# A change to a kernel

A Trainium2 kernel in raw Bass. Each change is traced through the code before it is run; then its result is given, and at the end why.

## The inputs

From the reference program:

~~~python
D_MODEL = 1024
BATCH = 1
SEQ = 1024
DEPTH = 2
DEC_BATCH = 8
DEC_SEQ = 1
PAST_LEN = 256
PAGE_SIZE = 128
MLSTM_HEADS = 4
MLSTM_DV = D_MODEL // 2 // MLSTM_HEADS
MLSTM_DK = MLSTM_DV // 2
MLSTM_CHUNK = 128
FOX_HEADS = 8
FOX_DH = D_MODEL // 2 // FOX_HEADS
Q_BLOCK = 128
RWKV_DH = 64
RWKV_HEADS = D_MODEL // RWKV_DH
RWKV_DECAY_RANK = 64
RWKV_A_RANK = 64
RWKV_G_RANK = 128
FFN_HIDDEN = -(-8 * D_MODEL // (3 * 256)) * 256
EPS = 1e-6
GN_EPS = 64e-5
IN_SIZES = (MLSTM_HEADS * MLSTM_DK, MLSTM_HEADS * MLSTM_DK, MLSTM_HEADS * MLSTM_DV, MLSTM_HEADS * MLSTM_DV,
            MLSTM_HEADS, MLSTM_HEADS, FOX_HEADS * FOX_DH, FOX_HEADS * FOX_DH, FOX_HEADS * FOX_DH, FOX_HEADS)
IN_COLS = sum(IN_SIZES)
MIX_WIDTH = MLSTM_HEADS * MLSTM_DV + FOX_HEADS * FOX_DH
kernel_name = 'mlstm_fox_rwkv7_hybrid_step'
~~~

The reference program's inputs, by name, type and shape:

~~~text
x_prompt: float32 [1, 1024, 1024]
x_sample: float32 [8, 1, 1024]
cache_fox_k: float32 [1, 20, 128, 8, 64]
cache_fox_v: float32 [1, 20, 128, 8, 64]
cache_fox_lf: float32 [1, 20, 128, 8]
state_mlstm_c: float32 [1, 8, 4, 64, 128]
state_mlstm_n: float32 [1, 8, 4, 64]
state_mlstm_m: float32 [1, 8, 4]
state_rwkv_s: float32 [1, 8, 16, 64, 64]
state_rwkv_shift: float32 [1, 8, 1024]
page_table: int32 [8, 2]
norm_g: float32 [2, 4, 1024]
hyb_w_in: float32 [1, 1024, 3088]
mlstm_i_bias: float32 [1, 4]
mlstm_f_bias: float32 [1, 4]
mlstm_out_g: float32 [1, 512]
fox_f_bias: float32 [1, 8]
hyb_w_out: float32 [1, 1024, 1024]
rwkv_mix: float32 [1, 6, 1024]
rwkv_w_r: float32 [1, 1024, 1024]
rwkv_w_k: float32 [1, 1024, 1024]
rwkv_w_v: float32 [1, 1024, 1024]
rwkv_w_o: float32 [1, 1024, 1024]
rwkv_w0: float32 [1, 1024]
rwkv_w1: float32 [1, 1024, 64]
rwkv_w2: float32 [1, 64, 1024]
rwkv_a0: float32 [1, 1024]
rwkv_a1: float32 [1, 1024, 64]
rwkv_a2: float32 [1, 64, 1024]
rwkv_g1: float32 [1, 1024, 128]
rwkv_g2: float32 [1, 128, 1024]
rwkv_k_k: float32 [1, 1024]
rwkv_k_a: float32 [1, 1024]
rwkv_r_k: float32 [1, 16, 64]
rwkv_ln_w: float32 [1, 1024]
rwkv_ln_b: float32 [1, 1024]
ffn_w_gate: float32 [2, 1024, 2816]
ffn_w_up: float32 [2, 1024, 2816]
ffn_w_down: float32 [2, 2816, 1024]
~~~

## The kernel

This version passes the check below. Parts that the changes do not touch are left out, as marked.

~~~python
import math
from contextlib import ExitStack
import numpy as np
import concourse.bass as bass
from concourse import mybir
F32 = mybir.dt.float32
F32R = mybir.dt.float32r
I32 = mybir.dt.int32
ALU = mybir.AluOpType
ACT = mybir.ActivationFunctionType
AX = mybir.AxisListType
P = 128
D = 1024
TP = 1024
NS = 8
T = TP + NS
KT = D // P
NCH = 3
CH = T // NCH
NT = TP // P
# ... lines 21 to 28 left out
FH, DH = 8, 64
# ... lines 30 to 32 left out
START = 1
LN2 = math.log(2.0)
class Steps:
    def __init__(self, sem, names):
        self.sem, self.names = sem, list(names)
# ... lines 38 to 41 left out
    def chain(self, eng, ins, name, n=None):
        ins.then_inc(self.sem, 1)
        eng.wait_ge(self.sem, (self[name] if n is None else self.of(name, n)) + START)
class Order:
    def __init__(self, sem, names, ahead, first, end, items):
        self.sem, self.value, self.done = sem, {}, 0
# ... lines 48 to 57 left out
def decoder_step(nc, io):
    with ExitStack() as ctx:
# ... lines 60 to 68 left out
        def sem(name):
            sems.append(ctx.enter_context(nc.semaphore(name)))
            return sems[-1]
        def start(eng, part):
            for s in sems[part::5]:
                eng.sem_inc(s, START)
        def dram(name, shape):
            return nc.dram_tensor(name, shape, F32, kind="Internal").ap()
        ident = sb("ident", [P, P])
        ones = sb("ones", [P, P])
        base_xT = take(KT * T * 4)
        xT = nc.alloc_sbuf_tensor_at("xT", [P, KT, T], F32, offset=base_xT)
# ... lines 81 to 106 left out
        gains = vecs[:, 0:64].rearrange("p (n k) -> p n k", k=KT)
        def vec(name, k):
            return vecs[:, VEC[name] + k:VEC[name] + k + 1]
        ROW = T * 4
        act_hi = at("hl", "act_hi", [P, KT, T], 0, F32R)
        act_lo = at("hl", "act_lo", [P, KT, T], KT * ROW, F32R)
        oT = at("o", "oT", [P, KT, T], 0)
# ... lines 114 to 116 left out
        hf = at("s", "hf", [P, 2, T], 0)
        acc = at("s", "acc", [P, T], 2 * ROW)
        sg = at("s", "sg", [P, T], 2 * ROW)
        rstd = at("s", "rstd", [P, T], 3 * ROW)
        lnv = at("s", "lnv", [P, T], 4 * ROW)
        stage = at("s", "stage", [P, 2, T], 3 * ROW)
        PS = ctx.enter_context(nc.psum_tensor("PS", [P, 8, 512], F32))
# ... lines 124 to 136 left out
        sq_ready, sq_used, ss_ready, ln_ready, rstd_ready = (
            sem(s) for s in ("sq_ready", "sq_used", "ss_ready", "ln_ready", "rstd_ready"))
        x_ready = sem("x_ready")
# ... lines 140 to 166 left out
        def setup_gpsimd(pool):
            pool.memset(w_raw[:, :, :, :], 0.0).then_inc(setup_done, 1)
            pool.memset(ident[:, :], 0.0).then_inc(setup_done, 1)
# ... lines 170 to 198 left out
        def load_x_tensor(pe):
            pe.wait_ge(setup_done, 8 + START)
            for t in range(NT):
                pe.wait_ge(x_loaded[t * XP // NT], 16 + START)
                for half in range(2):
                    if t >= 2:
                        pe.wait_ge(xt_free[half], t - 1 + START)
# ... lines 206 to 208 left out
                    mm.then_inc(xt_full[half], 1)
# ... lines 210 to 219 left out
            nc.tensor.transpose(PS[:, 5, P:172], vec_in[0:44, 1, :], ident[0:44, 0:44]).then_inc(vec_full, 1)
# ... lines 221 to 233 left out
        def load_x_scalar(act):
# ... lines 235 to 241 left out
            for t in range(NT):
# ... lines 243 to 249 left out
                x_copy(nc.scalar.copy, 0, t).then_inc(xt_free[0], 1)
# ... lines 251 to 255 left out
            nc.scalar.copy(xT[:, :, TP:T], PS[:, 0, 0:KT * NS].rearrange("p (k n) -> p k n", k=KT)).then_inc(xt_free[0], 1)
# ... lines 257 to 259 left out
            nc.scalar.activation(rstd[:, :], lnv[:, :], ACT.Exp, scale=-0.5).then_inc(rstd_ready, 1)
# ... lines 261 to 269 left out
        def sum_ready(eng, n):
            if n in SUMMED_ON_TENSOR:
                eng.wait_ge(sq_used, KT * n + START)
            else:
                eng.wait_ge(ss_ready, sum(x not in SUMMED_ON_TENSOR for x in range(1, n + 1)) + START)
# ... lines 275 to 281 left out
        def rstd_scalar(act, n):
            nc.scalar.preload_act_table_set("natural_log_exp_and_others")
            sum_ready(act, n)
            nc.scalar.activation(chunks(lnv[:, :]), banks(0), ACT.Ln, bias=EPS_C, scale=1.0 / D).then_inc(ln_ready, 1)
            act.wait_ge(ln_ready, n + START)
            nc.scalar.activation(rstd[:, :], lnv[:, :], ACT.Exp, scale=-0.5).then_inc(rstd_ready, 1)
# ... lines 288 to 292 left out
        def sum_vector(dve, n, k):
# ... lines 294 to 297 left out
            else:
                dve.wait_ge(sq_used, g + START)
                nc.vector.tensor_tensor(acc[:, :], acc[:, :], sq[:, k % 2, :], ALU.add).then_inc(sq_used, 1)
# ... lines 301 to 303 left out
        def stats_tensor(pe, n):
            if n in SUMMED_ON_TENSOR:
                pe.wait_ge(ln_ready, n - 1 + START)
# ... lines 307 to 329 left out
        def split_scalar(act, r):
            for k in range(KT):
                act.wait_ge(hf_ready, KT * made(r) + k + 1 + START)
                nc.scalar.copy(act_hi[:, k, :], hf[:, k % 2, :]).then_inc(hi_ready, 1)
        def normed(dve, n):
            dve.wait_ge(rstd_ready, n + 1 + START)
# ... lines 336 to 339 left out
        def add_normed_vector(dve, n, m):
            dve.wait_ge(rstd_ready, n + 1 + START)
            if n == 5:
                dve.wait_ge(x_back, 16 + START)
            for k in range(KT + 1):
                if k < KT:
                    if k >= 2:
                        dve.wait_ge(x_ready, KT * m + k - 1 + START)
                    nc.vector.scalar_tensor_tensor(hf[:, k % 2, :], oT[:, k, :], gains[:, n, k:k + 1], rstd[:, :],
                                                   ALU.mult, ALU.mult).then_inc(add_t, 1)
                if k >= 1:
                    dve.wait_ge(add_t, KT * m + k + START)
                    nc.vector.tensor_tensor(xT[:, k - 1, :], xT[:, k - 1, :], hf[:, (k - 1) % 2, :],
                                            ALU.add).then_inc(x_ready, 1)
        def load_w(sp, u, k, src, dst=None):
# ... lines 355 to 384 left out
        def load_pairs(sp, name, pairs, w, c0=0, k_off=0):
# ... lines 386 to 398 left out
        def keep_scalar(act, name, n, r):
            act.wait_ge(act_ready, KT * (r + 1) + START)
            for j in range(KT):
# ... lines 402 to 405 left out
                nc.scalar.copy(chunks(oT[:, j, :]), banks(u)).then_inc(psum_free[u], 1)
# ... lines 407 to 444 left out
        def ffn_scalar(act, l, n):
            k0, k1 = plan[f"ffn{l}"]
            h0 = l * HT
            def body(g, count):
                with act.Fori(0, count) as i:
# ... lines 450 to 453 left out
                    nc.scalar.copy(hid_hi[:, bass.ds(i, 1), :], hf[:, 0:1, :]).then_inc(hid_hi_ready, 1)
# ... lines 455 to 460 left out
        def ffn_vector(dve, l, m, norm):
# ... lines 462 to 464 left out
            nc.vector.memset(oT[:, :, :], 0.0).then_inc(o_zero, 1)
            dve.wait_ge(o_zero, l + 1 + START)
            def body(g, n):
                with dve.Fori(0, n) as i:
                    dve.wait_ge(psum_free[0], g * 8 + (i + (k0 + 1)) + START)
                    dve.wait_ge(psum_full[1], g * 8 + (i + (k1 + 1)) + START)
                    nc.vector.tensor_tensor(chunks(hf[:, 0, :]), banks(1), chunks(sg[:, :]), ALU.mult).then_inc(psum_free[1], 1)
# ... lines 472 to 476 left out
                with dve.Fori(0, KT // 2) as i:
                    for u, k in ((0, k0), (1, k1)):
                        dve.wait_ge(psum_full[u], g * 8 + (i + (k + n + 1)) + START)
                        tile = oT[:, bass.ds(2 * i + u, 1), :].rearrange("p o (c n) -> p (o c) n", c=NCH)
                        nc.vector.tensor_tensor(tile, banks(u), tile, ALU.add).then_inc(psum_free[u], 1)
            ffn_groups(dve, body)
            for j in range(KT):
                dve.wait_ge(psum_full[j % 2], HGROUPS * 8 + (k0, k1)[j % 2] + HREST + j // 2 + 1 + START)
                nc.vector.tensor_tensor(chunks(oT[:, j, :]), banks(j % 2), chunks(oT[:, j, :]), ALU.add).then_inc(psum_free[j % 2], 1)
# ... lines 486 to 495 left out
        cols = at("o", "cols", [P, NT, 96], 4096)
# ... lines 497 to 544 left out
        def gates_cols_tensor(pe):
# ... lines 546 to 551 left out
            nc.tensor.transpose(PS[0:NS, 7, 384:384 + FH], g_ff[:, TP:T], ident[0:FH, 0:FH]).then_inc(cols_full, 1)
        def gates_scalar(act):
# ... lines 554 to 558 left out
            nc.scalar.copy(row(g_ff[:, :]), PS[64:64 + FH, 0:3, 0:CH]).then_inc(psum_free[0], 1)
# ... lines 560 to 612 left out
        def proj_stored(eng, *tiles):
            for u in range(2):
                last = [t for t in tiles if t % 2 == u]
                if last:
                    eng.wait_ge(stored[u], 16 * (max(last) // 2 + 1) + START)
# ... lines 618 to 696 left out
        def ml_free(eng, name):
            r = MT.names.index(name)
            if r >= 2 and "." not in MT.names[r - 2]:
                owner = EV if MT.names[r - 2] in EV.names else EA
                eng.wait_ge(owner.sem, owner[MT.names[r - 2]] + START)
            elif r >= 2:
# ... lines 703 to 705 left out
                eng.wait_ge(owner.sem, owner[kept] + START)
            else:
                eng.wait_ge(cols_done, 3 + START)
# ... lines 709 to 749 left out
        def sample_tensor(pe, x):
# ... lines 751 to 765 left out
            if x == 30:
                ml_free(pe, "HM")
                pe.wait_ge(EV.sem, EV["hn"] + START)
                nc.tensor.transpose(PS[:, ml_bank("HM"), 0:BH], d_hn[:, :], ident[0:BH, 0:BH]).then_inc(MT.sem, 1)
        def sample_scalar(act, x):
            if x in (2, 3, 4):
                act.wait_ge(MT.sem, MT[f"X{x - 2}"] + START)
                nc.scalar.copy(d_tm1[:, 512 * (x - 2):512 * (x - 1)], PS[0:NS, ml_bank(f"X{x - 2}"), :]).then_inc(EA.sem, 1)
            if x == 12:
                act.wait_ge(MT.sem, MT["REP"] + START)
                nc.scalar.copy(d_rep[:, :], PS[:, ml_bank("REP"), 0:DV + 3]).then_inc(EA.sem, 1)
# ... lines 777 to 786 left out
        def sample_vector(dve, x):
            c = lambda ins, name: EV.chain(dve, ins, name)
            tt, ts, stt = nc.vector.tensor_tensor, nc.vector.tensor_scalar, nc.vector.scalar_tensor_tensor
# ... lines 790 to 862 left out
        def hybrid_gpsimd(pool):
# ... lines 864 to 867 left out
            for g in range(SLOTS):
# ... lines 869 to 876 left out
                for n, s in heads_at(g):
                    if s == 0:
# ... lines 879 to 881 left out
                        nc.gpsimd.tensor_tensor(ml_e[:, :, :], by(ml_M[:, :]), mask_st[:, :].rearrange("p (o n) -> p o n", o=1).broadcast_to([P, NT, P]),
                                                ALU.add).then_inc(MP.sem, 1)
# ... lines 884 to 956 left out
        def hybrid_scalar(act):
            for g in range(SLOTS):
# ... lines 959 to 961 left out
                for n, s in heads_at(g)[::-1]:
                    if s in (0, 1):
# ... lines 964 to 966 left out
                        nc.scalar.copy(ml_va[:, 4 * s:4 * s + 4, 0:DV], PS[:, ml_bank(f"V{s}.{n}"), :].rearrange("p (c n) -> p c n", c=4)).then_inc(MA.sem, 1)
# ... lines 968 to 978 left out
                    if s in (11, 12, 13):
# ... lines 980 to 982 left out
                        nc.scalar.copy(ml_num[:, a:b, :].rearrange("p c n -> p (c n)"), PS[:, ml_bank(f"N{j}.{n}"), 0:AV * (b - a)]).then_inc(MA.sem, 1)
# ... lines 984 to 1002 left out
        def hybrid_vector(dve):
# ... lines 1004 to 1007 left out
            for g in range(SLOTS):
                for n, s in heads_at(g):
# ... lines 1010 to 1019 left out
                    if s in (7, 8, 9):
# ... lines 1021 to 1024 left out
                        for i, c in enumerate(range(*C_GROUPS[j])):
                            if c:
                                dve.wait_ge(MV.sem, MV[f"c{c - 1}.{n}"] + START)
                            stt(ml_c[:, c + 1, 0:AV], ml_c[:, c, 0:AV], ml_wi[:, P * c + P - 1:P * c + P],
                                PS[0:DK, ml_bank(f"C{j}.{n}"), AV * i:AV * i + AV], ALU.mult, ALU.add).then_inc(MV.sem, 1)
# ... lines 1030 to 1113 left out
        def ring_free(eng, name):
            r = ring.index(name)
            if r >= 2:
                owner = FV if ring[r - 2] in FV.names else FA
                eng.wait_ge(owner.sem, owner[ring[r - 2]] + START)
# ... lines 1119 to 1332 left out
        def fox_scalar(act):
            def keep_kv(p, n, h):
# ... lines 1335 to 1344 left out
                nc.scalar.copy(dst[:, 4 * h:4 * h + 4, :].rearrange("p c d -> p (c d)"), PS[:, ring_bank(name), :]).then_inc(FA.sem, 1)
# ... lines 1346 to 1354 left out
            def keep_turned(j, e, c, n):
# ... lines 1356 to 1359 left out
                nc.scalar.copy(fx_pt[j % 2][:, e, c:c + n, :].rearrange("p c n -> p (c n)"), PS[:, ring_bank(name), 0:P * n]).then_inc(FA.sem, 1)
            def sample(j):
                if j == 3:
                    act.wait_ge(d_out, 64 + START)
                    for i in range(3):
                        act.wait_ge(FT.sem, FT[f"DX{i}"] + START)
                        nc.scalar.copy(d_tm[:, 512 * i:512 * i + 512], PS[0:NS, ring_bank(f"DX{i}"), :]).then_inc(FA.sem, 1)
# ... lines 1367 to 1369 left out
                if j == 26:
                    act.wait_ge(FT.sem, FT["DP"] + START)
                    nc.scalar.copy(d_pt[:, :, :].rearrange("p n b -> p (n b)"), PS[:, ring_bank("DP"), 0:2 * BF]).then_inc(FA.sem, 1)
                if j in (28, 31):
# ... lines 1374 to 1376 left out
                    for e in range(2):
                        nc.scalar.copy(d_of[64 * e:64 * e + 64, :, 4 * h:4 * h + 4], out[64 * e:64 * e + 64, :, 4 * h:4 * h + 4, e]).then_inc(FA.sem, 1)
# ... lines 1379 to 1382 left out
            for j in range(FSTEPS + 1):
# ... lines 1384 to 1392 left out
                if j and j % 4 == 0:
# ... lines 1394 to 1397 left out
                    nc.scalar.copy(fx_rb[:, :], PS[:, ring_bank(f"R{i}"), :]).then_inc(FA.sem, 1)
# ... lines 1399 to 1402 left out
        def fox_vector(dve):
            reduce = nc.vector.tensor_tensor_reduce
            def least(j, e):
# ... lines 1406 to 1415 left out
                if b:
                    reduce(out[:, 0:w], both[:, 0:w], fx_F[x][:, e, 0:w], 1.0, 3.0e38, ALU.add, ALU.min, fx_part[:, j, e:e + 1]).then_inc(FV.sem, 1)
                    dve.wait_ge(FV.sem, FV[f"part{j}.{e}"] + START)
                    first = fx_part[:, j, e:e + 1]
                reduce(out[:, w:w + P], both[:, w:w + P], fx_Fd[x][:, e, b, :], 1.0, first, ALU.add, ALU.min, fx_min[:, j, e:e + 1]).then_inc(FV.sem, 1)
            def sample(j):
                c = lambda ins, name: FV.chain(dve, ins, name)
                tt, ts, stt = nc.vector.tensor_tensor, nc.vector.tensor_scalar, nc.vector.scalar_tensor_tensor
# ... lines 1424 to 1437 left out
                if j == 25:
                    dve.wait_ge(FA.sem, FA["dexp"] + START)
                    c(nc.vector.reciprocal(d_inv[:, :], d_sumw[:, :]), "dinv")
                    c(ts(d_pr[:, :], d_pr[:, :], d_inv[:, :], None, ALU.mult), "dpr")
                if j == 27:
                    dve.wait_ge(d_wself_in, 16 + START)
                    for x in range(4):
                        c(tt(d_w2[:, x, :, :], ident[0:NS, 0:NS].rearrange("p (b o) -> p b o", o=1).broadcast_to([NS, NS, 2]),
                             d_wself[:, 2 * x:2 * x + 2].rearrange("p (o e) -> p o e", o=1).broadcast_to([NS, NS, 2]), ALU.mult), f"dw{x}")
                i = j - FIRST_PAGE
                if 0 <= i < NP:
# ... lines 1449 to 1452 left out
                    c(nc.vector.tensor_reduce(d_sc[:, p, FH * b:FH * b + FH], d_kq[:, :].rearrange("p (h d) -> p h d", h=FH), AX.X, ALU.add), f"sc{i}")
# ... lines 1454 to 1480 left out
        def mix_sync(sp, n, src, pieces):
            for i in pieces:
                sp.dma_start(oT[:, 2 * i:2 * i + 2, :], src.rearrange("(k p) t -> p k t", p=P)[:, 2 * i:2 * i + 2, :]).then_inc(mix_in[i], 16)
        def mix_split_scalar(act, r, n):
            for k in range(KT):
                act.wait_ge(mix_in[k // 2], 16 * n + 16 + START)
                nc.scalar.copy(act_hi[:, k, :], oT[:, k, :]).then_inc(hi_ready, 1)
        def mix_split_vector(dve, r, n):
            for k in range(KT):
                dve.wait_ge(mix_in[k // 2], 16 * n + 16 + START)
                dve.wait_ge(hi_ready, KT * r + k + 1 + START)
                nc.vector.tensor_tensor(act_lo[:, k, :], oT[:, k, :], act_hi[:, k, :].bitcast(F32), ALU.subtract).then_inc(act_ready, 1)
# ... lines 1493 to 1502 left out
        RW = {n: i * D for i, n in enumerate("rkvsag")}
# ... lines 1504 to 1510 left out
        lora_hi, lora_lo = (nc.alloc_sbuf_tensor_at(n, [P, T], F32R, offset=base_xT + i * ROW) for i, n in enumerate(("lora_hi", "lora_lo")))
        NZ = 4
        g2_hi, g2_lo = (nc.alloc_sbuf_tensor_at(n, [P, KT, P], F32R, offset=base_xT + (2 + i) * ROW) for i, n in enumerate(("g2_hi", "g2_lo")))
# ... lines 1514 to 1518 left out
        LORA = (("w", "wa", slice(0, 64), ACT.Tanh, "s"), ("a", "wa", slice(64, 128), ACT.Copy, "a"),
                ("g", "g", slice(0, 128), ACT.Sigmoid, "g"))
# ... lines 1521 to 1524 left out
        def act_free(eng, n, k):
            name = (LORA[n][1] if n < 3 else MIXES[n][0])
            if n == 0 and k == KT - 1:
                eng.wait_ge(lora_full, 1 + START)
            elif k == KT - 1:
                u, count = (0, 1) if n < 3 else (1, 4)
                eng.wait_ge(psum_full[u], plan[f"a_{name}"][u] + count + START)
            else:
                eng.wait_ge(act_used, (KT - 1) * (n + (n >= 3)) + k + 1 + START)
# ... lines 1534 to 1536 left out
        def shift_tensor(pe):
            pe.wait_ge(sh_loaded, 16 + START)
            for k in range(KT):
                mm = nc.tensor.transpose(PS[:, 6, NS * k:NS * k + NS], sh_in[:, P * k:P * k + P], ident[0:NS, 0:NS])
            mm.then_inc(sh_turned, 1)
            pe.wait_ge(xx_ready, 3 + START)
            for k in range(KT):
                mm = nc.tensor.transpose(PS[0:NS + 1, 6 + k // 4, P * (k % 4):P * (k % 4) + P], oT[:, k, TP - 1:T], ident[:, :])
            mm.then_inc(sh_full, 1)
        def shift_vector(dve):
            dve.wait_ge(rstd_ready, 5 + START)
            for k in range(KT):
                mm = nc.vector.scalar_tensor_tensor(oT[:, k, :], xT[:, k, :], gains[:, 4, k:k + 1], rstd[:, :], ALU.mult, ALU.mult)
# ... lines 1550 to 1552 left out
            nc.vector.tensor_tensor(xx[:, :, 1:TP], oT[:, :, 0:TP - 1], oT[:, :, 1:TP], ALU.subtract).then_inc(xx_ready, 1)
            nc.vector.tensor_scalar(xx[:, :, 0:1], oT[:, :, 0:1], -1.0, None, ALU.mult).then_inc(xx_ready, 1)
            dve.wait_ge(sh_turned, 1 + START)
            nc.vector.tensor_tensor(xx[:, :, TP:T], PS[:, 6, 0:KT * NS].rearrange("p (k n) -> p k n", k=KT),
                                    oT[:, :, TP:T], ALU.subtract).then_inc(xx_ready, 1)
            dve.wait_ge(xx_ready, 3 + START)
        def shift_scalar(act):
            act.wait_ge(sh_full, 1 + START)
            act.wait_ge(sq_used, KT * 4 + START)
            nc.scalar.copy(sh_out[:, :].rearrange("p (b n) -> p b n", b=2), PS[0:NS + 1, 6:8, :]).then_inc(sh_kept, 1)
# ... lines 1563 to 1565 left out
        def mixes_sync(sp):
# ... lines 1567 to 1574 left out
            sp.wait_ge(x_ready, 2 * KT + START)
            for i, rows in enumerate((slice(0, 4), slice(4, KT))):
                sp.dma_start(xkeep[:, rows.start * T:rows.stop * T], xT[:, rows, :].rearrange("p k t -> p (k t)")).then_inc(x_kept[i], 16)
# ... lines 1578 to 1610 left out
        def mixes_tensor(pe):
            def tile(n, u, k, full, also=lambda kt: None):
                pe.wait_ge(w_split[u], k + 1 + START)
                pe.wait_ge(psum_free[u], k + START)
                for kt in range(KT):
                    pe.wait_ge(act_ready, KT * (R0 + n) + kt + 1 + START)
                    for part, (w, x) in enumerate(((w_hi, act_hi), (w_hi, act_lo), (w_lo, act_hi))):
# ... lines 1618 to 1622 left out
            def second(n, j):
# ... lines 1624 to 1634 left out
                for part, (w, x) in enumerate(((hi, lora_hi), (hi, lora_lo), (lo, lora_hi))):
# ... lines 1636 to 1664 left out
        def mixes_scalar(act):
            def hi(n, ks):
                for k in ks:
# ... lines 1668 to 1670 left out
                    nc.scalar.copy(act_hi[:, k, :], hf[:, k % 2, :]).then_inc(hi_ready, 1)
            def first(n):
# ... lines 1673 to 1681 left out
                done, count = (lora_free, 1) if n == 0 else (psum_free[0], k0 + 1)
                nc.scalar.activation(chunks(lora[:, :])[rows], PS[rows, 0:3, 0:CH], func).then_inc(done, 1)
                act.wait_ge(done, count + START)
            def rounded(n):
# ... lines 1686 to 1691 left out
                nc.scalar.copy(lora_hi[rows, :], lora[rows, :]).then_inc(lora_hi_ready, 1)
            def keep(n, j):
# ... lines 1694 to 1701 left out
                if m == "g":
                    ins = nc.scalar.copy(dst, banks(1))
# ... lines 1704 to 1711 left out
            def store(n, u, i, k, row):
                act.wait_ge(psum_full[u], k + i + 1 + START)
                act.wait_ge(stored[u], (i + (S0 + 4 * (n - 3))) * 16 + START)
                nc.scalar.copy(chunks(stage[:, u, :]), banks(u)).then_inc(psum_free[u], 1)
# ... lines 1716 to 1753 left out
        def mixes_vector(dve):
            h0, a0 = KT * made(R0), KT * R0
            for g in range(KT * len(MIXES) + 1):
                if g < KT * len(MIXES):
# ... lines 1758 to 1760 left out
                    nc.vector.scalar_tensor_tensor(hf[:, k % 2, :], xx[:, k, :], vec("rwkv_mix", KT * i + k), oT[:, k, :],
                                                   ALU.mult, ALU.add).then_inc(hf_ready, 1)
                if g == 4 * KT + 1:
                    masks_vector(dve)
                if g >= 1:
# ... lines 1766 to 1770 left out
                    nc.vector.tensor_tensor(act_lo[:, k, :], hf[:, k % 2, :], act_hi[:, k, :].bitcast(F32), ALU.subtract).then_inc(act_ready, 1)
# ... lines 1772 to 1782 left out
        half = lambda e: slice(DH * e, DH * e + DH)
        arenas = {"xT": [base_xT, base_xT + KT * ROW], "regions": [base["hl"], base["s"] + 3 * ROW], "weights": [slots["w_hi"], slots["w_lo"] + 2 * KT * P * 4]}
# ... lines 1785 to 1791 left out
        for n in "rksavg":
            free_at[n] = arenas["xT"][0]
            f_in[n] = room(f"f_{n}", [P, 2, GP, P], "xT")
# ... lines 1795 to 1808 left out
        m_reset = room("m_reset", [P, GP, P], "xT")
        m_strict, m_incl, m_bd64, m_cen, m_bd32 = (room(f"m_{n}", [P, P], "xT") for n in ("strict", "incl", "bd64", "cen", "bd32"))
        m_lev, m_ic = room("m_lev", [P, 5, 32], "xT"), room("m_ic", [P, 32], "xT")
        c_mid, c_dm, c_D = room("c_mid", [P, 4, GP]), room("c_dm", [P, GP]), room("c_D", [P, 2, GP])
        c_oka = room("c_oka", [P, 8], "xT")
# ... lines 1814 to 1816 left out
        z_all = room("z_all", [P, len(EN), 8, NS], "xT")
# ... lines 1818 to 1827 left out
        R = {n: e_all[:, i, :] for i, n in enumerate(EN)}
# ... lines 1829 to 1831 left out
        s_kept = [buf[half(0), :, :, :].rearrange("v e q k -> v (e q k)") for buf in (q_rhs, q_u)]
        d_bd = {m: nc.alloc_sbuf_tensor_at(f"d_bd{m}", [P, P], F32, offset=free_at["v"] + 2048 + 512 * i) for i, m in enumerate((2, 4, 8, 16))}
        d_lev = {m: nc.alloc_sbuf_tensor_at(f"d_lev{m}", [P, P], F32, offset=free_at["g"] + 512 * i) for i, m in enumerate((1, 2, 4, 8, 16))}
        d_bd[1], d_bd[32], d_bd[64] = ident, m_bd32, m_bd64
# ... lines 1836 to 1849 left out
        quad = lambda i: slice(32 * i, 32 * i + 32)
# ... lines 1851 to 1942 left out
        def masks_vector(dve):
            tt, ts = nc.vector.tensor_tensor, nc.vector.tensor_scalar
            dve.wait_ge(GM.sem, GM["reset"] + START)
            VM.chain(dve, nc.vector.tensor_reduce(m_ic[:, :], ident[:, :].rearrange("p (q n) -> p n q", q=4), AX.X, ALU.add), "i0")
            for l, m in enumerate((1, 2, 4, 8, 16)):
                VM.chain(dve, nc.vector.tensor_reduce(m_lev[:, l, :], d_lev[m][:, :].rearrange("p (q n) -> p n q", q=4), AX.X, ALU.add), f"l{l}")
            VM.chain(dve, tt(m_cen[:, :], m_cen[:, :], ident[:, :], ALU.add), "cen")
            VM.chain(dve, ts(c_oka[:, :], vecs[:, VEC["rwkv_k_a"]:VEC["rwkv_k_a"] + 8], -1.0, 1.0, ALU.mult, ALU.add), "oka")
        def scan_gpsimd(pool):
# ... lines 1952 to 1956 left out
            for k in range(-2, ITEMS + 1):
# ... lines 1958 to 1988 left out
                if 0 <= o:
# ... lines 1990 to 1992 left out
                    tt(q_o[:, o % 2, :, :], q_y[:, :, :], f_f[:, o % 4, :, :], ALU.mult).then_inc(BG.sem, BG.turn("be", o))
                    pool.wait_ge(BG.sem, BG.of("be", o))
                    tt(q_o[:, o % 2, :, :], q_o[:, o % 2, :, :], f_e[:, o % 4, :, :], ALU.add).then_inc(BG.sem, BG.turn("o", o))
# ... lines 1996 to 2003 left out
                if s < ITEMS:
# ... lines 2005 to 2008 left out
                    tt(bv, bv, per_pair("rwkv_ln_b", g), ALU.add).then_inc(BG.sem, BG.turn("ea", s))
# ... lines 2010 to 2013 left out
        def scan_tensor(pe):
            mm = nc.tensor.matmul
            def turn(src):
                for q in range(GP):
                    ins = nc.tensor.transpose(PS[:, 4, P * q:P * q + P], src[:, q, :], ident[:, :])
# ... lines 2019 to 2021 left out
            def scores(b, left, right):
                for q in range(GP):
                    for e in range(2):
                        ins = mm(PS[:, b + e, P * q:P * q + P], left[half(e), q, :], right[half(e), q, :], start=True, stop=True)
# ... lines 2026 to 2040 left out
            for k in range(-2, ITEMS + 1):
# ... lines 2042 to 2046 left out
                if live_n:
# ... lines 2048 to 2055 left out
                    for q in range(GP):
                        for e in range(2):
                            ins = mm(PS[:, 6 + e, DH * q:DH * q + DH], f_A[half(e), x, q, :], S[half(e), q, :],
# ... lines 2059 to 2088 left out
                if live_n:
                    pe.wait_ge(BA.sem, BA.of("tK", n))
                    for q in range(GP):
                        for e in range(2):
                            col = slice(P * q + DH * e, P * q + DH * e + DH)
                            mm(PS[half(e), 7, DH * q:DH * q + DH], t_K[:, x, col], t_V[:, n % 3, col], start=(q == 0), stop=False, skip_group_check=True)
# ... lines 2095 to 2102 left out
                if live_n:
                    pe.wait_ge(BV.sem, BV.of("u", n))
                    pe.wait_ge(BA.sem, BA.of("tB", n))
                    for q in range(GP):
                        for e in range(2):
                            col = slice(P * q + DH * e, P * q + DH * e + DH)
                            ins = mm(PS[half(e), 7, DH * q:DH * q + DH], t_B[:, x, col], q_u[:, e, q, :], start=False, stop=True, skip_group_check=True)
# ... lines 2110 to 2120 left out
                if live_n:
# ... lines 2122 to 2124 left out
                    for q in range(GP):
                        for e in range(2):
                            mm(PS[half(e), 5, P * q:P * q + P], t_V[:, n % 3, P * q + DH * e:P * q + DH * e + DH], g_RK[:, x, GP * e + q, :],
# ... lines 2128 to 2137 left out
                if live_n:
                    for q in range(GP):
                        for e in range(2):
                            mm(PS[half(e), 5, P * q:P * q + P], S[half(e), q, :], f_R[half(e), n % 3, q, :], start=False, stop=False, skip_group_check=True)
# ... lines 2142 to 2148 left out
                if live_n:
                    for q in range(GP):
                        for e in range(2):
                            ins = mm(PS[half(e), 5, P * q:P * q + P], q_u[:, e, q, :], g_RB[:, x, GP * e + q, :], start=False, stop=True, skip_group_check=True)
# ... lines 2153 to 2168 left out
                if live_i:
                    pe.wait_ge(BA.sem, BA.of("w21", i))
                    pe.wait_ge(BG.sem, BG.of("xad", i))
                    for h in range(GH):
                        ins = mm(PS[half(1), 2, DH * h:DH * h + DH], g_N[half(0), i % 2, h, DH:P], i_Xa[half(0), h, :], start=True, stop=True)
# ... lines 2174 to 2181 left out
                if live_i:
                    pe.wait_ge(BA.sem, BA.of("t64", i))
                    pe.wait_ge(BG.sem, BG.of("diag", i))
                    for h in range(GH):
                        ins = mm(PS[half(0), 3, DH * h:DH * h + DH], i_T64[half(1), h, :], i_XT[half(1), h, DH:P], start=True, stop=True)
# ... lines 2187 to 2207 left out
            for g in range(NG):
                for q in range(GP):
                    ins = nc.tensor.transpose(PS[0:DH, 6 + g, P * q:P * q + P], q_S[:, g, NT % 2, q, :], ident[:, :])
                ins.then_inc(SC["s_turned"], 1)
        def scan_scalar(act):
# ... lines 2213 to 2215 left out
            for k in range(-2, ITEMS + 1):
# ... lines 2217 to 2219 left out
                def keep_T(m):
                    of = s if m == 2 else i
                    act.wait_ge(BP.sem, BP.of(f"pT{m}", of))
                    nc.scalar.copy(wide(i_T[:, :, :]), PS[:, 2, 0:32 * GH]).then_inc(BA.sem, BA.turn(f"t{m}", of))
# ... lines 2224 to 2281 left out
                if live_s:
                    act.wait_ge(BP.sem, BP.of("ptV", s))
                    nc.scalar.copy(t_V[:, s % 3, :], PS[:, 4, :]).then_inc(BA.sem, BA.turn("tV", s))
# ... lines 2285 to 2287 left out
                    for b in range(4):
                        ins = nc.scalar.copy(i_nc[quad(b), :, :], two_banks(0)[quad(b), :, quad(b)])
                    ins.then_inc(BA.sem, BA.turn("nc", s))
                    nc.scalar.copy(g_N[:, x, :, :], two_banks(0)).then_inc(BA.sem, BA.turn("n", s))
                if live_i:
                    act.wait_ge(BP.sem, BP.of("pT32", i))
                    nc.scalar.copy(wide(i_T[:, :, :]), PS[:, 2, 0:32 * GH]).then_inc(BA.sem, BA.turn("t32", i))
                if live_s:
                    act.wait_ge(BP.sem, BP.of("ptB", s))
                    nc.scalar.copy(t_B[:, x, :], PS[:, 4, :]).then_inc(BA.sem, BA.turn("tB", s))
                if live_i:
                    act.wait_ge(BP.sem, BP.of("pX32", i))
                    act.wait_ge(BG.sem, BG.of("diag", i))
                    nc.scalar.copy(i_Xa[quad(1), :, quad(0)], PS[quad(1), 3, 0:32 * GH].rearrange("p (h t) -> p h t", t=32)).then_inc(BA.sem, BA.turn("w21", i))
                    for b in (0, 2):
                        ins = nc.scalar.copy(i_XT[quad(b), :, quad(b + 1)], PS[quad(b), 3, 32 * GH:64 * GH].rearrange("p (h t) -> p h t", t=32))
                    ins.then_inc(BA.sem, BA.turn("x21", i))
                    act.wait_ge(BP.sem, BP.of("pT64", i))
                    nc.scalar.copy(wide(i_T64[half(1), :, :]), PS[half(1), 2, :]).then_inc(BA.sem, BA.turn("t64", i))
                if live_n:
                    act.wait_ge(BP.sem, BP.of("pY", n))
                    if live_o:
                        act.wait_ge(BG.sem, BG.of("be", o))
                    nc.scalar.copy(q_y[:, :, :], bank(5)).then_inc(BA.sem, BA.turn("y", n))
                if live_s:
                    act.wait_ge(in_b[s % 2], 32 * (s // 2 + 1) + START)
                    if s >= 4:
                        act.wait_ge(BG.sem, BG.of("be", s - 4))
# ... lines 2316 to 2319 left out
                    nc.scalar.copy(t_K[:, x, :], PS[:, 4, :]).then_inc(BA.sem, BA.turn("tK", s))
                    keep_T(2)
                    act.wait_ge(BP.sem, BP.of("pRK", s))
                    nc.scalar.copy(g_RK[:, x, :, :], two_banks(0)).then_inc(BA.sem, BA.turn("rkc", s))
            for g in range(NG):
                act.wait_ge(SC["s_turned"], g + 1 + START)
                nc.scalar.copy(s_kept[g], PS[0:DH, 6 + g, :]).then_inc(SC["s_copied"], 1)
        def sample_update(dve, j):
# ... lines 2328 to 2331 left out
            rows = slice(VR * v, VR * v + VR)
# ... lines 2333 to 2342 left out
            if o == 1:
                c(nc.vector.tensor_reduce(e_sa[:, rows], t, AX.X, ALU.add), "sa")
# ... lines 2345 to 2352 left out
            if o == 6:
                c(tt(S, S, t, ALU.add), "s2")
            if o == 7:
                c(tt(t, S, by_k(R["r"]), ALU.mult), "tr")
            if o == 8:
                c(nc.vector.tensor_reduce(e_y[:, rows], t, AX.X, ALU.add), "y")
        def sample_mean(dve):
            c = lambda ins, name: QV.chain(dve, ins, name)
            c(nc.vector.tensor_reduce(e_mu[:, :], e_y[:, :], AX.X, ALU.add), "mu1")
            c(nc.vector.tensor_scalar(e_mu[:, :], e_mu[:, :], 1.0 / DH, None, ALU.mult), "mu2")
            c(nc.vector.tensor_scalar(e_y[:, :], e_y[:, :], e_mu[:, :], None, ALU.subtract), "yc")
        def sample_norm(dve):
# ... lines 2365 to 2368 left out
            c(nc.vector.scalar_tensor_tensor(e_y[:, :], e_y[:, :], e_rs[:, :], R["l"], ALU.mult, ALU.add), "yb")
            c(tt(e_y[:, :], e_y[:, :], R["e"], ALU.add), "ye")
            c(tt(e_y[:, :], e_y[:, :], R["g"], ALU.mult), "yg")
            c(nc.vector.transpose(e_yt[:, :], e_y[:, :]), "yt")
        def scan_vector(dve):
            tt, ts, stt = nc.vector.tensor_tensor, nc.vector.tensor_scalar, nc.vector.scalar_tensor_tensor
            column = lambda ap: ap.rearrange("p (q o) -> p q o", o=1)
            dve.wait_ge(SC["region"], 1 + START)
            for k in range(-2, ITEMS + 1):
# ... lines 2378 to 2382 left out
                def add_X(m):
                    dve.wait_ge(BP.sem, BP.of(f"pX{m}", i))
                    X, XT = (wide(i_X[:, i % 2, w, :, :]) for w in range(2))
                    tt(X, PS[:, 3, 0:32 * GH], X, ALU.add).then_inc(BV.sem, BV.turn(f"xs{m}", i))
                    dve.wait_ge(BV.sem, BV.of(f"xs{m}", i))
                    nc.vector.transpose(XT, X).then_inc(BV.sem, BV.turn(f"x{m}", i))
                if live_s:
# ... lines 2390 to 2392 left out
                    nc.vector.tensor_tensor_scan(wide(f_cs[:, :, :]), wide(m_reset[:, :, :]), wide(f_in["s"][:, x, :, :]), 0.0, ALU.mult, ALU.add).then_inc(BV.sem, BV.turn("cs", s))
                    dve.wait_ge(BV.sem, BV.of("cs", s))
                    ts(column(c_mid[:, s % 4, :]), f_cs[:, :, P - 1:P], 0.5, None, ALU.mult).then_inc(BV.sem, BV.turn("mid", s))
                    dve.wait_ge(BV.sem, BV.of("mid", s))
                    tt(f_cs[:, :, :], f_cs[:, :, :], column(c_mid[:, s % 4, :]).broadcast_to([P, GP, P]), ALU.subtract).then_inc(BV.sem, BV.turn("cc", s))
                if live_n:
                    if n:
                        dve.wait_ge(BA.sem, BA.of("D", n - 1))
                    if live_s:
                        tt(c_dm[:, :], c_mid[:, n % 4, :], c_mid[:, s % 4, :], ALU.add).then_inc(BV.sem, BV.turn("dm", n))
                    else:
                        nc.vector.tensor_copy(c_dm[:, :], c_mid[:, n % 4, :]).then_inc(BV.sem, BV.turn("dm", n))
                if k == -1:
# ... lines 2406 to 2409 left out
                    ZV.chain(dve, stt(z_kp[:, :, :], z_kp[:, :, :], 1.0, z_in["k"][:, :, :], ALU.add, ALU.mult), "kp")
                if k == 1:
                    dve.wait_ge(ZT.sem, ZT["ss"] + START)
                    ts(z_ns[:, :, :], PS[:, 4, 0:8 * NS].rearrange("p (k t) -> p k t", t=NS), 1e-24, None, ALU.max).then_inc(ZV.sem, 1)
# ... lines 2414 to 2435 left out
                if live_s:
                    dve.wait_ge(BP.sem, BP.of("pkk", s))
                    ts(f_ns[:, :, :], bank(4), 1e-24, None, ALU.max).then_inc(BV.sem, BV.turn("ss", s))
# ... lines 2439 to 2458 left out
                if live_n:
# ... lines 2460 to 2462 left out
                    tt(new, PS[:, 7, 0:DH * GP].rearrange("p (q v) -> p q v", v=DH), q_S[:, gn, cn % 2, :, :], ALU.add).then_inc(BV.sem, BV.turn("st", n))
# ... lines 2464 to 2478 left out
                if live_s:
# ... lines 2480 to 2483 left out
                    tt(i_X[:, x, 1, :, :], i_C[:, 0, :, :], every(m_ic, GH), ALU.add).then_inc(BV.sem, BV.turn("xi", s))
                    dve.wait_ge(BV.sem, BV.of("xi", s))
                    nc.vector.transpose(wide(i_X[:, x, 0, :, :]), wide(i_X[:, x, 1, :, :])).then_inc(BV.sem, BV.turn("xt", s))
                    dve.wait_ge(BP.sem, BP.of("pAK", s))
                    tt(g_AK[:, x, :, :], two_banks(0), every(m_strict, GH), ALU.mult).then_inc(BV.sem, BV.turn("ak", s))
                piece(6)
                piece(7)
                if live_s:
                    dve.wait_ge(BP.sem, BP.of("pbon", s))
                    if s >= 4:
                        dve.wait_ge(BG.sem, BG.of("o", s - 4))
                    tt(f_e[:, s % 4, :, :], bank(4), f_in["v"][:, x, :, :], ALU.mult).then_inc(BV.sem, BV.turn("bv", s))
                    dve.wait_ge(BP.sem, BP.of("pRB", s))
                    tt(g_RB[:, x, :, :], two_banks(0), every(m_incl, GH), ALU.mult).then_inc(BV.sem, BV.turn("rb", s))
                if live_i:
                    dve.wait_ge(BP.sem, BP.of("pX64", i))
                    nc.vector.tensor_copy(i_XT[half(0), :, DH:P], PS[half(0), 3, :].rearrange("p (h t) -> p h t", t=DH)).then_inc(BV.sem, BV.turn("tr", i))
        y_out = at("h", "y_out", [P, NT, D], 0)
# ... lines 2502 to 2529 stand in the diff
                    sp.dma_start(io["y_sample"][:, 0, :], ys_out[:, :]).then_inc(y_stored, 16)
            sp.wait_ge(y_stored, 16 * (NT + 1) + START)
            sp.wait_ge(sh_stored, 32 + START)
        block = ctx.enter_context(nc.Block())
        @block.sync
        def _(sp):
            start(sp, 0)
            load_x_sync(sp)
            gates_sync(sp)
            hybrid_sync(sp)
            fox_sync(sp)
            out_weights(sp, "out0", w_out, range(1))
            fox_end_sync(sp)
            mix_sync(sp, 0, mix, range(2))
# ... lines 2544 to 2551 left out
            sp.dma_start(xT[:, :, :].rearrange("p k t -> p (k t)"), xkeep[:, :]).then_inc(x_back, 16)
# ... lines 2553 to 2595 left out
        def _(act):
            start(act, 3)
            load_x_scalar(act)
            split_scalar(act, 0)
            gates_scalar(act)
            hybrid_scalar(act)
            fox_scalar(act)
            mix_split_scalar(act, 1, 0)
            keep_scalar(act, "out0", 1, 1)
            stats_scalar(act, 2, xT, lambda eng, k: eng.wait_ge(x_ready, 0 * KT + k + 1 + START))
            split_scalar(act, 2)
            ffn_scalar(act, 0, 3)
            stats_scalar(act, 4, xT, lambda eng, k: eng.wait_ge(x_ready, 1 * KT + k + 1 + START))
            shift_scalar(act)
            mixes_scalar(act)
            scan_scalar(act)
            mix_split_scalar(act, 9, 1)
            keep_scalar(act, "out1", 5, 9)
# ... lines 2614 to 2620 stand in the diff
            load_x_vector(dve)
            split_vector(dve, 0, normed(dve, 0))
            gates_vector(dve)
            gates_cols_vector(dve)
            hybrid_vector(dve)
            fox_vector(dve)
            mix_split_vector(dve, 1, 0)
            stats_vector(dve, 1)
            add_normed_vector(dve, 1, 0)
            split_vector(dve, 2, normed(dve, 2))
            ffn_vector(dve, 0, 2, 3)
            add_normed_vector(dve, 3, 1)
            shift_vector(dve)
            mixes_vector(dve)
            scan_vector(dve)
            mix_split_vector(dve, 9, 1)
            stats_vector(dve, 5)
# ... lines 2638 to 2645 stand in the diff
    'rwkv_w_o', 'rwkv_w0', 'rwkv_w1', 'rwkv_w2', 'rwkv_a0', 'rwkv_a1', 'rwkv_a2', 'rwkv_g1', 'rwkv_g2',
    'rwkv_k_k', 'rwkv_k_a', 'rwkv_r_k', 'rwkv_ln_w', 'rwkv_ln_b', 'ffn_w_gate', 'ffn_w_up', 'ffn_w_down']
_OUTS = [('y_prompt', (1, 1024, 1024)), ('y_sample', (8, 1, 1024)), ('p_fox_k', (1, 1, 1024, 8, 64)),
    ('p_fox_v', (1, 1, 1024, 8, 64)), ('p_fox_lf', (1, 1, 1024, 8)), ('p_mlstm_c', (1, 1, 4, 64, 128)),
    ('p_mlstm_n', (1, 1, 4, 64)), ('p_mlstm_m', (1, 1, 4)), ('p_rwkv_s', (1, 1, 16, 64, 64)),
    ('p_rwkv_shift', (1, 1, 1024)), ('s_fox_k', (1, 8, 1, 8, 64)), ('s_fox_v', (1, 8, 1, 8, 64)),
    ('s_fox_lf', (1, 8, 1, 8)), ('s_mlstm_c', (1, 8, 4, 64, 128)), ('s_mlstm_n', (1, 8, 4, 64)),
    ('s_mlstm_m', (1, 8, 4)), ('s_rwkv_s', (1, 8, 16, 64, 64)), ('s_rwkv_shift', (1, 8, 1024))]
def kernel(**inputs):
    import numpy as _np
    import concourse.bacc as _bacc
    from concourse import mybir as _mybir
    from concourse.bass_utils import run_bass_kernel_spmd as _run
    nc = _bacc.Bacc("TRN2", target_bir_lowering=False, num_devices=1)
# ... lines 2660 to 2664 left out
    for i, (name, shape) in enumerate(_OUTS):
# ... lines 2666 to 2669 left out
~~~

## The check

Each version is built for the chip and then run in the instruction-level simulator with its race detector on. The run must end, and the outputs must be finite and agree with the reference within bounds. A version can fail by a data race, a semaphore race, a deadlock, NaN or inf, wrong values, a read of memory that it has not written, or a refusal by the build. The simulator fills memory that was never written with NaN and refuses most reads of bytes that still belong to an earlier tile. The race detector takes semaphore waits and drains, with what follows from them, as order. Queue order serves between TensorE's matmuls and transposes, except in the row-tile case below; on another engine it does not order a compute instruction's write after an earlier compute instruction's read, whatever the distance. It also counts as data races, when nothing orders them, two engines on one PSUM bank and 32-partition quadrant, reads included; two matmuls from different row tiles of one tiling mode into one bank and quadrant; and two Pool instructions in which different Q7 cores both read or both write the same 16 partitions, the cores being counted from each operand's start partition. A wait on an engine's compute instruction covers its earlier compute instructions. Most reads of SBUF or PSUM bytes last written under another tensor's name are refused, padding included.

## Change 1, to the kernel above

~~~diff
--- before.py
+++ after.py
@@ -2502,28 +2502,52 @@
         ys_out = at("s", "ys_out", [NS, D], 0)
         y_full, y_free = [sem("y_full0"), sem("y_full1")], [sem("y_free0"), sem("y_free1")]
         y_stored = sem("y_stored")
+        y_term, y_made = sem("y_term"), sem("y_made")
+        Y_PARTS = (slice(0, TP // 2), slice(TP // 2, T))
+        def y_part(t):
+            return 0 if t < NT // 2 else 1
+        y_free_last = sem("y_free_last")
+        def y_copied(half, t):
+            return (y_free_last, t - NT // 2 + 1) if half == 1 and t >= NT // 2 else (y_free[half], t + 1)
+        def y_freed(eng, half, t):
+            s, count = y_copied(half, t)
+            eng.wait_ge(s, count + START)
+        def y_vector(dve):
+            dve.wait_ge(rstd_ready, 8 + START)
+            for p, cols in enumerate(Y_PARTS):
+                for k in range(KT + 1):
+                    q = KT * p + k
+                    if k < KT:
+                        if q >= 2:
+                            dve.wait_ge(y_made, q - 1 + START)
+                        nc.vector.scalar_tensor_tensor(hf[:, q % 2, cols], oT[:, k, cols], gains[:, 7, k:k + 1], rstd[:, cols],
+                                                       ALU.mult, ALU.mult).then_inc(y_term, 1)
+                    if k >= 1:
+                        dve.wait_ge(y_term, q + START)
+                        nc.vector.tensor_tensor(xT[:, k - 1, cols], xT[:, k - 1, cols], hf[:, (q - 1) % 2, cols], ALU.add).then_inc(y_made, 1)
         def y_tensor(pe):
-            pe.wait_ge(x_ready, 4 * KT + START)
+            pe.wait_ge(ln_ready, 7 + START)
             for t in range(NT + 1):
+                pe.wait_ge(y_made, KT * (y_part(t) + 1) + START)
                 for half in range(2):
-                    if t >= 1:
-                        pe.wait_ge(y_free[half], t + START)
+                    if t >= 2:
+                        y_freed(pe, half, t - 2)
                     n = P if t < NT else NS
                     for k in range(4):
-                        mm = nc.tensor.transpose(PS[0:n, half, P * k:P * k + P], xT[:, 4 * half + k, P * t:P * t + n], ident[:, :])
+                        mm = nc.tensor.transpose(PS[0:n, 2 * (t % 2) + half, P * k:P * k + P], xT[:, 4 * half + k, P * t:P * t + n], ident[:, :])
                     mm.then_inc(y_full[half], 1)
-        def y_copy(eng, half, copy):
-            eng.wait_ge(x_ready, 4 * KT + START)
-            for t in range(NT + 1):
-                eng.wait_ge(y_full[half], t + 1 + START)
-                if t < NT:
-                    copy(y_out[:, t, 512 * half:512 * half + 512], PS[:, half, :]).then_inc(y_free[half], 1)
-                else:
-                    copy(ys_out[:, 512 * half:512 * half + 512], PS[0:NS, half, :]).then_inc(y_free[half], 1)
+        def y_copy(eng, halves, copy, ts):
+            for t in ts:
+                for half in halves(t):
+                    eng.wait_ge(y_full[half], t + 1 + START)
+                    if t < NT:
+                        copy(y_out[:, t, 512 * half:512 * half + 512], PS[:, 2 * (t % 2) + half, :]).then_inc(y_copied(half, t)[0], 1)
+                    else:
+                        copy(ys_out[:, 512 * half:512 * half + 512], PS[0:NS, 2 * (t % 2) + half, :]).then_inc(y_copied(half, t)[0], 1)
         def y_sync(sp):
             for t in range(NT + 1):
                 for half in range(2):
-                    sp.wait_ge(y_free[half], t + 1 + START)
+                    y_freed(sp, half, t)
                 if t < NT:
                     sp.dma_start(io["y_prompt"][0, P * t:P * t + P, :], y_out[:, t, :]).then_inc(y_stored, 16)
                 else:
@@ -2614,7 +2638,7 @@
             stats_scalar(act, 6, xT, lambda eng, k: eng.wait_ge(x_ready, 2 * KT + k + 1 + START))
             split_scalar(act, 10)
             ffn_scalar(act, 1, 7)
-            y_copy(act, 0, nc.scalar.copy)
+            y_copy(act, lambda t: (0, 1) if t < NT // 2 else (0,), nc.scalar.copy, range(NT + 1))
         @block.vector
         def _(dve):
             start(dve, 4)
@@ -2638,8 +2662,8 @@
             add_normed_vector(dve, 5, 2)
             split_vector(dve, 10, normed(dve, 6))
             ffn_vector(dve, 1, 10, 7)
-            add_normed_vector(dve, 7, 3)
-            y_copy(dve, 1, nc.vector.tensor_copy)
+            y_vector(dve)
+            y_copy(dve, lambda t: (1,), nc.vector.tensor_copy, range(NT // 2, NT + 1))
 _INS = ['x_prompt', 'x_sample', 'cache_fox_k', 'cache_fox_v', 'cache_fox_lf', 'state_mlstm_c', 'state_mlstm_n',
     'state_mlstm_m', 'state_rwkv_s', 'state_rwkv_shift', 'page_table', 'norm_g', 'hyb_w_in', 'mlstm_i_bias',
     'mlstm_f_bias', 'mlstm_out_g', 'fox_f_bias', 'hyb_w_out', 'rwkv_mix', 'rwkv_w_r', 'rwkv_w_k', 'rwkv_w_v',
~~~

### Trace

1. The hunks in order.
   - First hunk, names: new semaphores `y_term`, `y_made`, `y_free_last`. New `Y_PARTS` (columns 0:512 and 512:1032), `y_part`, `y_copied`, `y_freed`.
   - `y_vector`: VectorE, replaces `add_normed_vector(dve, 7, 3)`. It touches hf, oT, gains, rstd and xT by column part.
   - `y_tensor`: waits `ln_ready` and `y_made` in place of `x_ready`. Output moves from banks 0,1 to banks `2 * (t % 2) + half`.
   - `y_copy`: takes a halves function and a range of t, and loses its `x_ready` wait.
   - `y_sync`: waits through `y_freed`.
   - Second hunk: ScalarE copies both halves for t<4, then half 0 for t 4..8.
   - Third hunk: VectorE runs `y_vector`, then copies half 1 for t 4..8.

2. The three semaphores: do they receive their START? All are made by `sem(...)`, which appends to `sems` before `block` is created. `start(eng, part)` walks `sems[part::5]`, and parts 0, 3 and 4 are visible among five. Their index only extends the list, and any sems after them shift to another starter. The increments of `y_made` come at the end of VectorE's program, behind waits on the other engines' work, so the start increments are long past. The total count cannot be formed from the printed lines, and growth is three.

3. `y_vector` by hand. p=0,k=0: q=0, term into hf slot 0, y_term 1. k=1: q=1, term into slot 1, y_term 2; waits y_term≥1 and adds row 0, y_made 1. k=2: q=2, waits y_made≥1, which is the add that read slot 0, then overwrites slot 0. k=8: q=8, no term; waits y_term≥8, adds row 7 from slot 7%2=1, y_made 8. p=1,k=0: q=8, waits y_made≥7, and the seventh add (index 6) read slot 0; the term goes to slot 0, y_term 9. k=1: q=9, waits y_made≥8, term to slot 1, y_term 10; then waits y_term≥9 and adds index 8 from slot 0 to row 0, columns 512:1032. k=7: q=15, waits y_made≥14. k=8: q=16, waits y_term≥16, adds index 15, y_made 16. Each RAW and WAR carries a wait.

4. Do q=0 and q=1 overwrite hf while an earlier reader lives? `dve.wait_ge(rstd_ready, 8 + START)` precedes them. The Exp of norm 7 is the eighth increment, by `normed(dve, n)` waiting n+1. The norm 7 sum follows the oT results, which follow the last down projection, which consumed the hidden rows made from hf. That wait also puts the final oT adds and the norm 6 reads of xT behind. The slots and the rstd operand are those of the removed call, so no earlier reader gains exposure.

5. TensorE reads of xT against VectorE writes. For t=0..3, y_part 0, wait y_made≥8: columns 0 to 511 are final. VectorE meanwhile writes 512:1032, which is disjoint. For t=4..8, wait y_made≥16; t=8 reads columns 1024:1032, inside the second part. A miscounted boundary would show at t=3, whose end is 128·4=512, equal to `TP // 2`.

6. First writes to banks 0 to 3. Could Ln of norm 7 still read `banks(0)`? `pe.wait_ge(ln_ready, 7 + START)`: `rstd_scalar` waits n after its own increment, so norm 7 gives 7. Independently, y_made≥8 follows rstd_ready 8, which follows that Ln. Bank 3 was probably part of `banks(1)`, whose definition is left out. The last visible VectorE readers of it are the final oT adds of `ffn_vector`, earlier on VectorE than the y_made increments, and a wait on an instruction covers its earlier ones. ScalarE's earlier PSUM reads precede its rstd increment. So whichever banks these are, the order holds.

7. Bank turnover. t=0 uses 0,1; t=1 uses 2,3; t=2 uses 0,1 after `y_freed(pe, half, 0)`, i.e. y_free[half]≥1. t=4, half 1, bank 1: waits y_copied(1,2) = y_free[1]≥3, ScalarE's copy of t=2. t=5, half 1, bank 3: y_free[1]≥4. t=6, half 1: y_copied(1,4) = y_free_last≥1, VectorE's. t=8: half 0 y_free[0]≥7, half 1 y_free_last≥3. Can ScalarE's read of bank 1 at t=2 meet VectorE's at t=4? VectorE waits y_full[1]≥5, produced after TensorE saw the former finish. The PSUM page forbids even two readers sharing a bank and quadrant, and here the halves live in distinct banks at any time.

8. Counts and semaphore races. y_free[0]: nine ScalarE increments. y_free[1]: four ScalarE increments (t 0..3). y_free_last: five VectorE increments, values t−3, with t=8 giving 5. Each semaphore has one incrementing engine after start, so splitting off y_free_last keeps ScalarE and VectorE from both meeting one wait. y_full[half] is TensorE only, reaching 9. VectorE starts at wait 5, which is monotone. The final inc on the fourth transpose covers the three before it, since matmuls complete in order.

9. Deadlock: TensorE at t=4 needs all 16 adds. VectorE's adds wait only on its own semaphores and rstd_ready, never on copies. ScalarE drains t=0..3 alone. Afterwards TensorE's half 1 needs VectorE, which is by then in `y_copy`. Each consumer goes through t in TensorE's order. There is no cycle.

10. Removed `x_ready` waits: does y_out in region "h" get written early? Copies now begin behind y_full[half]≥1, which implies TensorE's earlier FFN matmuls (readers of the hidden tiles) and y_made≥8. The old order is therefore implied. No remaining printed wait asks x_ready for 4·KT; the `stats_scalar` call for norm 6 asks at most 3·KT.

11. ys_out overlaps hf slot 0 (bytes 0 to 4095 of region s, hf row 4128 bytes). It is written only at t=8, after y_full≥9, hence after y_made≥16 and the last read of slot 0. Both halves of its 1024 columns are written, 0:512 by ScalarE and 512:1024 by VectorE, before `y_freed(sp, 0, 8)` and `y_freed(sp, 1, 8)` let the DMA read. The name is fresh on every byte read.

12. Legality: fp32 SBUF operands for the terms, all starting at partition 0; transposes of [128,n] into PS[0:n] within 512 columns; copies of 512 fp32 from one bank. The local names `half` and `cols` shadow outer ones only inside their functions. `y_copy` arguments match the order eng, halves, copy, ts.

13. Values: xT + oT·gain·rstd is unchanged per element, and every column of both parts is covered once.

14. Weighing: no fault found. The riskiest new access is the overlap of TensorE's transposes with VectorE's second part, together with the reuse of bank 1 across engines. It is closed by `pe.wait_ge(y_made, KT * (y_part(t) + 1) + START)` and `y_freed(pe, half, t - 2)`. What remains uncertain is the unseen semaphore total. The forecast is a pass.

Verdict before the run: it passes the check (chance of passing: 92 in 100).

### Result

The version passed the check. It also gave the right result on a Trainium2 chip.

## Why change 1 passed

A near version failed with a semaphore race:

~~~text
SemaphoreRace: DVE (I-23988) increments semaphore 249:y_free1 from 5 to 6 and is not ordered after SP (I-1845)'s wait for it >= 5, which can be met by Activation (I-20764) (incremented it to 5) and also by this update: on hardware the wait may pass after either.
~~~

From that version to this one:

~~~diff
--- before.py
+++ after.py
@@ -2507,4 +2507,10 @@
         def y_part(t):
             return 0 if t < NT // 2 else 1
+        y_free_last = sem("y_free_last")
+        def y_copied(half, t):
+            return (y_free_last, t - NT // 2 + 1) if half == 1 and t >= NT // 2 else (y_free[half], t + 1)
+        def y_freed(eng, half, t):
+            s, count = y_copied(half, t)
+            eng.wait_ge(s, count + START)
         def y_vector(dve):
             dve.wait_ge(rstd_ready, 8 + START)
@@ -2526,5 +2532,5 @@
                 for half in range(2):
                     if t >= 2:
-                        pe.wait_ge(y_free[half], t - 1 + START)
+                        y_freed(pe, half, t - 2)
                     n = P if t < NT else NS
                     for k in range(4):
@@ -2536,11 +2542,11 @@
                     eng.wait_ge(y_full[half], t + 1 + START)
                     if t < NT:
-                        copy(y_out[:, t, 512 * half:512 * half + 512], PS[:, 2 * (t % 2) + half, :]).then_inc(y_free[half], 1)
+                        copy(y_out[:, t, 512 * half:512 * half + 512], PS[:, 2 * (t % 2) + half, :]).then_inc(y_copied(half, t)[0], 1)
                     else:
-                        copy(ys_out[:, 512 * half:512 * half + 512], PS[0:NS, 2 * (t % 2) + half, :]).then_inc(y_free[half], 1)
+                        copy(ys_out[:, 512 * half:512 * half + 512], PS[0:NS, 2 * (t % 2) + half, :]).then_inc(y_copied(half, t)[0], 1)
         def y_sync(sp):
             for t in range(NT + 1):
                 for half in range(2):
-                    sp.wait_ge(y_free[half], t + 1 + START)
+                    y_freed(sp, half, t)
                 if t < NT:
                     sp.dma_start(io["y_prompt"][0, P * t:P * t + P, :], y_out[:, t, :]).then_inc(y_stored, 16)
~~~

The easiest place to break was the handover of half 1 from ScalarE to VectorE at t=4. In the near version both engines incremented `y_free[1]`: ScalarE for t=0..3 (START 1, so 2 up to 5), then VectorE for t=4 (5 to 6). `sp.wait_ge(y_free[half], t + 1 + START)` asks for 5 at t=3. VectorE's copy of t=4 needs `y_full[1]`, and TensorE sent that after waiting only for the copy of t=2. Nothing orders it after ScalarE's copy of t=3 or after SP's wait. The message names exactly this: DVE's increment from 5 to 6, Activation's to 5, and SP's wait for 5. By the count, VectorE's increment could stand in for ScalarE's, and SP could store `y_out[:, 3, :]` with half 1 unfinished. TensorE's wait before reusing bank 3 at t=5 asked for the same 5. Neither effect was run.

This version gives VectorE's copies their own semaphore. `y_copied` returns `(y_free_last, t - NT // 2 + 1)` for half 1 from t=4. `y_copy` increments through it, and `y_tensor` and `y_sync` wait through `y_freed`. Thus `y_free[1]` stops at 5, by ScalarE alone, and `y_free_last` runs from 2 to 6, by VectorE alone. The deciding rule is that an increment which a wait did not count, and which could stand in for one it counted, must be ordered after that wait or after the increments it counted; the check's message shows it broken.

The trace in hindsight. The forecast was right. Step 8 decided it: four ScalarE increments on `y_free[1]`, five VectorE increments on `y_free_last`, one incrementing engine each. Step 7 gave the matching waits for the bank turnover, and its counts recompute. Step 6 guessed at `banks(1)` ("probably part of"), step 4 inferred the order before norm 7, and step 10 named the earlier users of region "h"; all three rested on left-out lines. The pass settles for the simulator those orders and the doubt about the total of semaphores. The separate chip run gave the right result.

To carry over. When work that one engine signalled is split between two engines, check every wait on the shared semaphore for whether an increment of the second engine that it does not count is ordered neither after the wait nor after the increments it counts; here a separate semaphore per incrementing engine closed it.
